# A change to a kernel

A Trainium2 kernel in Tile. Each change is traced through the code before it is run; then its result is given, and at the end why.

## The inputs

From the reference program:

~~~python
D_MODEL = 1024
BATCH = 1
SEQ = 512
DEPTH = 1
CHUNK = 64
Q_BLOCK = 128
EPS = 1e-6
FOX_HEADS = 4
FOX_DIM = 128
GDN_HEADS = 4
GDN_DK = 128
GDN_DV = 128
GDN_CONV = 4
SB_HEADS = 4
SB_DIM = 128
MEM_TOKENS = 256
MEM_HEADS = 4
MEM_DIM = 128
D_FF = 2816
FFN_CONV = 3
N_BRANCH = 3
FOX_W = FOX_HEADS * FOX_DIM
GDN_KW = GDN_HEADS * GDN_DK
GDN_VW = GDN_HEADS * GDN_DV
SB_W = SB_HEADS * SB_DIM
MEM_W = MEM_HEADS * MEM_DIM
IN_SPLITS = (
    FOX_W, FOX_W, FOX_W, FOX_HEADS,
    GDN_KW, GDN_KW, GDN_VW, GDN_HEADS, GDN_HEADS, GDN_VW,
    SB_W, SB_W, SB_W,
    N_BRANCH * D_MODEL,
)
N_IN = sum(IN_SPLITS)
kernel_name = "hybrid_fox_gdn_stickbreak_encoder"
~~~

The reference program's inputs, by name, type and shape:

~~~text
x: float32 [1, 512, 1024]
mem: float32 [1, 256, 1024]
norm_mix: float32 [1, 1024]
w_in: float32 [1, 1024, 8204]
fox_fbias: float32 [1, 4]
fox_qnorm: float32 [1, 128]
fox_knorm: float32 [1, 128]
gdn_conv: float32 [1, 4, 1536]
gdn_a_log: float32 [1, 4]
gdn_dt_bias: float32 [1, 4]
gdn_onorm: float32 [1, 128]
gate_bias: float32 [1, 3072]
w_oa: float32 [1, 512, 1024]
w_ob: float32 [1, 512, 1024]
w_oc: float32 [1, 512, 1024]
w_out: float32 [1, 1024, 1024]
norm_xq: float32 [1, 1024]
norm_mem: float32 [1, 1024]
w_mq: float32 [1, 1024, 512]
w_mkv: float32 [1, 1024, 1024]
mq_norm: float32 [1, 128]
mk_norm: float32 [1, 128]
w_mo: float32 [1, 512, 1024]
norm_ffn: float32 [1, 1024]
w_up: float32 [1, 1024, 5632]
ffn_conv: float32 [1, 3, 5632]
ffn_conv_b: float32 [1, 5632]
w_down: float32 [1, 2816, 1024]
~~~

## The kernel

This version passes the check below.

~~~python
import math
from contextlib import ExitStack
import numpy as np
import concourse.bass as bass
import concourse.tile as tile
from concourse import mybir
F32 = mybir.dt.float32
F32R = mybir.dt.float32r
BF16 = mybir.dt.bfloat16
AF = mybir.ActivationFunctionType
ALU = mybir.AluOpType
AX = mybir.AxisListType
P = 128
DB, MB, GB = 3, 3, 2
WB = (3, 2, 2)
DEFERRED = ("gk", "gq")
CROSS = "k0 q0 k1 q1 w0 k2 q2 w1 k3 q3 w2 w3 v"
ORDER = """K Q N V q R k v p0 F0 p1 F1 f0 S0 p2 S1 F2 p3 f1 e s0 S2 F3 z l f2 n0 n1 S3 n2 n3 n4 n5 f3 s1 s2
s3 n6 a0 a1 n7 c0 y0 y1 y2 y3 c1 b0 b1"""
D = 1024
T = 512
KC = D // P
M = 256
DFF = 2816
NF = DFF // P
H = 4
C = 64
EPS = 1e-6
NEG = -1e30
SCALE = P ** -0.5
COLS = {}
_n = 0
for _name, _w in (("norm_mix", 8), ("norm_mem", 8), ("norm_xq", 8), ("norm_ffn", 8),
                  ("fox_q", 1), ("fox_k", 1), ("mq", 1), ("mk", 1), ("onorm", 1),
                  ("gate_bias", 24), ("gdn_conv", 48), ("ffn_conv", 132), ("ffn_conv_b", 44),
                  ("row_bias", 1), ("row_alog", 1), ("row_sign", 1), ("eps", 1)):
    COLS[_name] = _n
    _n += _w
NCOLS = _n
CONST = {}
_n = 0
for _name, _w in (("ident", P), ("tri", P), ("mask_t", P), ("blk", 4), ("blk_low", 4), ("blk_up", 4)):
    CONST[_name] = (_n, _w)
    _n += _w
NCONST = _n
UNITS = {}
_n = 0
for _name, _w in (("gk", 4), ("gq", 4), ("rows", 1), ("gv", 4), ("f", 12), ("s", 12), ("gate0", 8), ("woa", 4),
                  ("gate2", 8), ("woc", 4), ("gz", 4), ("gate1", 8), ("wob", 4),
                  ("wout", 8), ("mq", 4), ("mk", 4), ("mv", 4), ("mo", 4), ("up", 44), ("down", 22)):
    UNITS[_name] = _n
    _n += _w
NUNITS = _n
def build(nc, tc, ctx, x_t, mem_t, w, cols_d, const_d, unit_d, out_t, dbg=None):
    cp = ctx.enter_context(tc.tile_pool(name="cp", bufs=1))
    wp = ctx.enter_context(tc.tile_pool(name="wp", bufs=3))
    sp = ctx.enter_context(tc.tile_pool(name="sp", bufs=2))
    pd = ctx.enter_context(tc.tile_pool(name="pd", bufs=DB, space=bass.MemoryType.PSUM))
    pm = ctx.enter_context(tc.tile_pool(name="pm", bufs=MB, space=bass.MemoryType.PSUM))
    pg = ctx.enter_context(tc.tile_pool(name="pg", bufs=GB, space=bass.MemoryType.PSUM))
    V, S, G, PE = nc.vector, nc.scalar, nc.gpsimd, nc.tensor
    pool = {}
    def tiles_of(which, tag, bufs, shape=(T,)):
        def alloc(name, dt=F32, n=None):
            return pool[which].tile([P, *(shape if n is None else (n,))], dt, tag=tag, name=name, bufs=bufs)
        return alloc
    work = tiles_of("work", "n", 4)
    awork = tiles_of("work", "w", 8)
    vwork = tiles_of("work", "v", 2)
    gwork = tiles_of("gdn", "gw", 7)
    gkeep = tiles_of("gdn", "gk", 18)
    atile = tiles_of("attn", "a", 16)
    hquad = tiles_of("h", "h", 4, (4, T))
    xquad = tiles_of("late", "xr", 2, (4, T))
    ztile = tiles_of("cross", "z", 18)
    nwork = tiles_of("cross", "zn", 12)
    zquad = tiles_of("cross", "zq", 4, (4, T))
    hidden = tiles_of("hidden", "hid", 2 * NF)
    ptile = tiles_of("pair", "p", 13)
    def dense_ps(name):
        return pd.tile([P, T], F32, tag="d", name=name)
    def misc_ps(name):
        return pm.tile([P, T], F32, tag="m", name=name)
    def gdn_ps(name):
        return pg.tile([P, T], F32, tag="g", name=name)
    def dump(name, ap):
        if dbg is not None and name in dbg:
            nc.sync.dma_start(dbg[name], ap)
    def exp_ln_tables():
        tc.keep_in_program_order(S.preload_act_table_set("natural_log_exp_and_others"))
    def in_one_go(after, tiles, func):
        with tc.issue_after(after.ins), tc.high_priority():
            for t in tiles:
                S.activation(t, t, func)
            exp_ln_tables()
    cols = cp.tile([P, NCOLS], F32, tag="cols", name="cols")
    const = cp.tile([P, NCONST], F32, tag="const", name="const")
    def col(name, i=0, lo=0, hi=P):
        return cols[lo:hi, COLS[name] + i:COLS[name] + i + 1]
    def cst(name):
        o, n = CONST[name]
        return const[:, o:o + n]
    eps = col("eps")
    gains = cols[:, COLS["fox_q"]:COLS["onorm"] + 1]
    ident = cst("ident")
    ones = cp.tile([P, P], F32, tag="ones", name="ones")
    ones_r = cp.tile([P, P], F32R, tag="ones_r", name="ones_r")
    units = {}
    def load_unit(u):
        raw = wp.tile([P, 1024], F32, tag="wraw", name=f"wraw{u}", bufs=WB[0])
        nc.sync.dma_start(raw, w[u])
        return raw
    def split_unit(u):
        raw = units.pop(u) if u in units else load_unit(u)
        hi = wp.tile([P, 1024], F32R, tag="whi", name=f"whi{u}", bufs=WB[1])
        lo = wp.tile([P, 1024], F32R, tag="wlo", name=f"wlo{u}", bufs=WB[2])
        S.activation(hi, raw, AF.Copy)
        V.tensor_tensor(lo, raw, hi.bitcast(F32), ALU.subtract)
        return hi, lo
    def split(src, alloc, name):
        hi = alloc(name + "h", F32R)
        lo = alloc(name + "l", F32R)
        S.activation(hi, src, AF.Copy)
        V.tensor_tensor(lo, src, hi.bitcast(F32), ALU.subtract)
        return hi, lo
    def split_scaled(src, hi, lo, g):
        S.activation(hi, src, AF.Copy, scale=g)
        V.scalar_tensor_tensor(lo, src, g, hi.bitcast(F32), ALU.mult, ALU.subtract)
        return hi, lo
    def mm3(ps, unit, blocks, xs, first, last):
        hi, lo = unit
        for i, (b, (xh, xl)) in enumerate(zip(blocks, xs)):
            PE.matmul(ps, hi[:, b], xh, start=first and i == 0, stop=False)
            PE.matmul(ps, hi[:, b], xl, start=False, stop=False)
        for i, (b, (xh, _)) in enumerate(zip(blocks, xs)):
            PE.matmul(ps, lo[:, b], xh, start=False, stop=last and i == len(xs) - 1)
    def block(i, n=P):
        return slice(i * P, i * P + n)
    def project(u, xs, name, n=T):
        ps = dense_ps(name)
        mm3(ps[:, :n], split_unit(u), [block(k) for k in range(KC)], xs, True, True)
        return ps
    def project_tokens(u, xs, name, nt):
        ps = [dense_ps(f"{name}{t}") for t in range(nt)]
        for g in range(4):
            hi, lo = split_unit(u + g)
            for t in range(nt):
                for q in range(2):
                    kc = 2 * g + q
                    s = slice(q * T, q * T + T)
                    b = slice(t * P, t * P + P)
                    xh, xl = xs[kc][0][:, b], xs[kc][1][:, b]
                    PE.matmul(ps[t], xh, hi[:, s], start=kc == 0, stop=False)
                    PE.matmul(ps[t], xh, lo[:, s], start=False, stop=False)
                    PE.matmul(ps[t], xl, hi[:, s], start=False, stop=kc == KC - 1)
        return ps
    def project_heads(u, ys, name, n=4):
        for g in range(n):
            unit = split_unit(u + g)
            for q in range(2):
                ps = dense_ps(f"{name}{2 * g + q}")
                mm3(ps, unit, [block(4 * q + k) for k in range(4)], ys, True, True)
                yield 2 * g + q, ps
    def rsqrt(ps, name, scale, n=T, work=work):
        a = work(name + "a", F32, n)
        b = work(name + "b", F32, n)
        S.activation(a, ps, AF.Ln, bias=eps, scale=scale)
        S.activation(a, a, AF.Exp, scale=-0.5)
        S.activation(b, a, AF.Square, scale=math.sqrt(scale))
        V.scalar_tensor_tensor(b, ps, EPS / scale, b, ALU.add, ALU.mult)
        V.scalar_tensor_tensor(a, b, -3.0, a, ALU.add, ALU.mult)
        return a
    def head_norm(src, name, scale, n=T, work=work, psum=misc_ps, light=False):
        sq = work(name + "s", F32, n)
        S.activation(sq, src, AF.Square)
        ps = psum(name + "p")
        if light:
            PE.matmul(ps[:, :n], ones, sq, start=True, stop=True)
        else:
            hi, lo = split(sq, lambda name, dt: work(name, dt, n), name)
            PE.matmul(ps[:, :n], ones_r, hi, start=True, stop=False)
            PE.matmul(ps[:, :n], ones_r, lo, start=False, stop=True)
        return rsqrt(ps[:, :n], name, scale, n, work)
    def sum_squares(tiles, name, eng, n=T):
        acc = work(name + "0", F32, n)
        S.activation(acc, tiles[0], AF.Square)
        for i, t in enumerate(tiles[1:]):
            sq = work(f"{name}{i + 1}", F32, n)
            S.activation(sq, t, AF.Square)
            eng.tensor_tensor(acc, acc, sq, ALU.add)
        return acc
    def load_mem(name, alloc):
        out = []
        for k in range(4):
            t = alloc(f"{name}{k}")
            nc.sync.dma_start(t, mem_t[:, k])
            out += [t[:, :M], t[:, M:]]
        return out
    def split_mem(tiles, name, alloc):
        out = []
        for k in range(0, KC, 2):
            hi = alloc(f"{name}h{k}", F32R)
            lo = alloc(f"{name}l{k}", F32R)
            for q in range(2):
                s = slice(q * M, q * M + M)
                out.append(split_scaled(tiles[k + q], hi[:, s], lo[:, s], col("norm_mem", k + q)))
        return out
    def open_pool(name, stack):
        pool[name] = stack.enter_context(tc.tile_pool(name=name, bufs=1))
    open_pool("h", ctx)
    open_pool("work", ctx)
    mixing = ExitStack()
    open_pool("attn", mixing)
    open_pool("pair", mixing)
    gdn_stage = ExitStack()
    open_pool("gdn", gdn_stage)
    nc.sync.dma_start(cols, cols_d)
    hs = []
    for k in range(KC):
        t = ptile(f"x{k}")
        nc.sync.dma_start(t, x_t[:, k])
        hs.append(t)
        if k in (0, 2, 5):
            u = UNITS["gk"] + len(units)
            units[u] = load_unit(u)
    nc.sync.dma_start(const, const_d)
    exp_ln_tables()
    V.tensor_scalar(gains, gains, -0.5, None, ALU.mult)
    G.memset(ones, 1.0)
    V.tensor_copy(ones_r, ones)
    xs, acc = [], None
    for k in range(KC):
        sq = work(f"xsq{k}")
        S.activation(sq, hs[k], AF.Square)
        xs.append(split_scaled(hs[k], gkeep(f"xh{k}", F32R), gkeep(f"xl{k}", F32R), col("norm_mix", k)))
        if acc is not None:
            V.tensor_tensor(sq, sq, acc, ALU.add)
        acc = sq
    ps = misc_ps("xps")
    PE.matmul(ps, ones, acc, start=True, stop=True)
    r_x = cp.tile([P, T], F32, tag="rh", name="r_x")
    V.tensor_scalar(r_x, rsqrt(ps, "rx", 1.0 / D), -0.5, None, ALU.mult)
    gl = cp.tile([P, H, 8], F32, tag="gl", name="gl")
    egl = cp.tile([P, H, 8], F32, tag="egl", name="egl")
    ident_b = cp.tile([P, P], BF16, tag="identb", name="identb")
    V.tensor_copy(ident_b, ident)
    mkt = cp.tile([P, P], BF16, tag="mkt", name="mkt")
    V.tensor_copy(mkt, cst("mask_t"))
    mkt2 = mkt[:, None, :].to_broadcast([P, 4, P])
    def v4(t):
        return t.rearrange("p (a b) -> p a b", a=4)
    def normalize():
        for k in range(KC):
            if k % 4 == 0:
                two = hquad(f"hh{k // 4}", F32R), hquad(f"hl{k // 4}", F32R)
            hi, lo = two[0][:, k % 4], two[1][:, k % 4]
            t = hs[k]
            V.scalar_tensor_tensor(t, t, col("norm_mix", k), r_x, ALU.mult, ALU.mult)
            S.activation(hi, t, AF.Copy)
            V.tensor_tensor(lo, t, hi.bitcast(F32), ALU.subtract)
            hs[k] = hi, lo
    conv = {}
    raws = {}
    def project_conv(g):
        raws[g] = []
        for h in range(H):
            u = UNITS[g] + h
            t = atile(f"{g}u{h}")
            if g in DEFERRED:
                V.tensor_tensor(t, project(u, xs, f"{g}{h}"), r_x, ALU.mult)
            else:
                S.activation(t, project(u, hs, f"{g}{h}"), AF.Copy)
            raws[g].append(t)
    def convolve(g, base):
        conv[g] = cs = [ptile(f"{g}{h}") for h in range(H)]
        for h in range(H):
            t, c, w = raws[g][h], conv[g][h], 4 * (base + h)
            last = S.activation(c, t, AF.Copy, scale=col("gdn_conv", w + 3))
            for i in (1, 2, 3):
                V.scalar_tensor_tensor(c[:, i:], t[:, :T - i], col("gdn_conv", w + 3 - i), c[:, i:], ALU.mult, ALU.add)
        in_one_go(last, cs, AF.Silu)
    R = 96
    rh = rl = None
    rc = cp.tile([P, 4, 3, H], F32, tag="rcol", name="rcol")
    ngc = cp.tile([P, 4, H], F32, tag="ngc", name="ngc")
    beta = cp.tile([P, 4, H], F32, tag="beta", name="beta")
    bege = cp.tile([P, 4, H], F32, tag="bege", name="bege")
    tail = cp.tile([P, 4, H], F32, tag="tail", name="tail")
    def scalars():
        nonlocal rh, rl
        ps = dense_ps("rows")
        mm3(ps[:R, :], split_unit(UNITS["rows"]), [block(k, R) for k in range(KC)], hs, True, True)
        u1 = work("rows_u")
        u2 = work("rows_e")
        msk = work("rows_m")
        ncoef = cp.tile([P, 1], F32, tag="ncoef", name="ncoef")
        G.memset(msk[0:32], 1.0)
        G.memset(msk[32:64], 0.0)
        G.memset(msk[64:96], 1.0)
        G.memset(msk[64:96, 0::C], 0.0)
        V.tensor_scalar(u1[:R], ps[:R, :], col("row_bias", 0, 0, R), col("row_sign", 0, 0, R), ALU.add, ALU.mult)
        S.activation(u2[:R], u1[:R], AF.Abs)
        S.activation(u2[:R], u2[:R], AF.Exp, scale=-1.0)
        S.activation(u2[:R], u2[:R], AF.Ln, bias=1.0)
        V.scalar_tensor_tensor(u1[:R], u1[:R], 0.0, u2[:R], ALU.max, ALU.add)
        S.activation(ncoef[:R], col("row_alog", 0, 0, R), AF.Exp)
        V.tensor_scalar(u1[:R], u1[:R], ncoef[:R], -1.0, ALU.mult, ALU.mult)
        rows = work("rows")
        V.tensor_tensor_scan(rows[:R], msk[:R], u1[:R], 0.0, ALU.mult, ALU.add)
        dump("rows", rows[:R])
        rh = cp.tile([P, T], F32R, tag="rh", name="rh")
        rl = cp.tile([P, T], F32R, tag="rl", name="rl")
        S.activation(rh[:R], rows[:R], AF.Copy)
        V.tensor_tensor(rl[:R], rows[:R], rh[:R].bitcast(F32), ALU.subtract)
        ps = misc_ps("rcol")
        for t in range(4):
            PE.transpose(ps[:, t * R:t * R + R], rows[:R, t * P:t * P + P], ident[:R, :R])
        V.tensor_copy(rc, ps[:, :4 * R].rearrange("p (a b c) -> p a b c", a=4, b=3)[:, :, :, :H])
        V.tensor_scalar(ngc, rc[:, :, 2], -1.0, None, ALU.mult)
        S.activation(beta, rc[:, :, 1], AF.Exp)
        V.tensor_tensor(bege, rc[:, :, 1], rc[:, :, 2], ALU.add)
        S.activation(bege, bege, AF.Exp)
    def select(ps, kind, h, stop=True):
        sel = sp.tile([P, P], F32R, tag="sel", name=f"sel_{kind}{h}")
        def unit(r):
            return ident[:R, r:r + 1].to_broadcast([R, P])
        if kind == "-c":
            V.tensor_scalar(sel[:R], unit(h), -1.0, None, ALU.mult)
        else:
            V.tensor_copy(sel[:R], unit(64 + h))
        PE.matmul(ps, sel[:R], rh[:R], start=True, stop=False)
        PE.matmul(ps, sel[:R], rl[:R], start=False, stop=stop)
    def blocks(name):
        return gwork(name).rearrange("p (a b) -> p a b", a=16)
    comp = blocks("comp")
    comp_low = blocks("comp_low")
    G.memset(comp_low, 0.0)
    atts = [gkeep(f"att{i}") for i in range(2)]
    prep = []
    def prep_head(h):
        cq, ck, cv = (conv[g][h] for g in ("gq", "gk", "gv"))
        rk = head_norm(ck, f"gkn{h}", 1.0, work=gwork, psum=gdn_ps, light=True)
        V.scalar_tensor_tensor(ck, ck, -0.5, rk, ALU.mult, ALU.mult)
        rq = head_norm(cq, f"gqn{h}", 1.0, work=gwork, psum=gdn_ps, light=True)
        V.scalar_tensor_tensor(cq, cq, -0.5 * SCALE, rq, ALU.mult, ALU.mult)
        q, k = cq, ck
        pt = gdn_ps(f"pt{h}")
        select(pt, "g", h)
        qg = gkeep(f"qg{h}")
        S.activation(qg, pt, AF.Exp)
        V.tensor_copy(gl[:, h, :], pt[:, C - 1::C])
        PE.matmul(v4(pt), ident_b, mkt2, start=False, stop=True, skip_group_check=True)
        et = gwork(f"et{h}")
        for t in range(4):
            s = slice(t * P, t * P + P)
            S.activation(et[:, s], pt[:, s], AF.Exp, bias=ngc[:, t, h:h + 1])
        S.activation(egl[:, h, :], gl[:, h, :], AF.Exp)
        for f in range(2):
            b = slice(f * C, f * C + C)
            V.tensor_tensor(tail[b, :, h], gl[b, h, f::2], rc[b, :, 2, h], ALU.subtract)
        S.activation(tail[:, :, h], tail[:, :, h], AF.Exp)
        pk = gdn_ps(f"pk{h}")
        pq = gdn_ps(f"pq{h}")
        for t in range(4):
            s = slice(t * P, t * P + P)
            PE.matmul(pk[:, s], k[:, s], k[:, s], start=True, stop=True)
            PE.matmul(pq[:, s], k[:, s], q[:, s], start=True, stop=True)
        hh = slice(4 * h, 4 * h + 4)
        for m in range(4):
            b = slice(m * 32, m * 32 + 32)
            V.tensor_tensor(comp[b, hh, :], v4(pk)[b, :, b], v4(et)[b, :, b], ALU.mult)
            if m % 2 == 0:
                c = slice(m * 32 + 32, m * 32 + 64)
                V.tensor_tensor(comp_low[b, hh, :], v4(pk)[b, :, c], v4(et)[b, :, c], ALU.mult)
        att = atts[h // 2][:, h % 2 * 256:h % 2 * 256 + 256].rearrange("p (a b) -> p a b", a=4)
        for f in range(2):
            b = slice(f * C, f * C + C)
            V.tensor_tensor(att[b], v4(pq)[b, :, b], v4(et)[b, :, b], ALU.mult)
        pkt = gdn_ps(f"pkt{h}")
        pvt = gdn_ps(f"pvt{h}")
        kb = gkeep(f"kb{h}")
        kt = gkeep(f"kt{h}")
        vb = gkeep(f"vb{h}")
        for t in range(4):
            s = slice(t * P, t * P + P)
            PE.transpose(pkt[:, s], k[:, s], ident)
            PE.transpose(pvt[:, s], cv[:, s], ident)
        for dst, src, c in ((kb, pkt, bege), (kt, pkt, tail), (vb, pvt, beta)):
            V.tensor_tensor(v4(dst), v4(src), c[:, :, h:h + 1].to_broadcast([P, 4, P]), ALU.mult)
        V.tensor_tensor(qg, q, qg, ALU.mult)
        prep.append((kb, kt, vb, qg, att))
    inverse = []
    bup = cp.tile([P, 4, H, 4], F32, tag="bup", name="bup")
    def eliminate():
        low = [ptile(f"low{f}").rearrange("p (j i) -> p j i", j=32) for f in range(2)]
        inv = gwork("inv")
        nc.scalar.dma_start(inv, unit_d)
        inv = inv.rearrange("p (i c) -> p i c", i=32)
        for f in range(2):
            s = slice(16 * f, 16 * f + 16)
            V.transpose(low[f].rearrange("p j i -> p i j"),
                        comp[:, :, None, s].to_broadcast([P, 16, 2, 16]).rearrange("p h c i -> p i h c"))
        bl = cp.tile([P, 32], F32, tag="bl", name="bl")
        V.transpose(bl, beta.rearrange("p t h -> p h t")[:, :, :, None].to_broadcast([P, H, 4, 2]))
        for f in range(2):
            V.tensor_tensor(low[f], low[f], bl[:, None, 16 * f:16 * f + 16].to_broadcast([P, 32, 16]), ALU.mult)
        V.tensor_tensor(bup, beta[:, :, :, None].to_broadcast([P, 4, H, 4]),
                        cst("blk_up")[:, None, None, :].to_broadcast([P, 4, H, 4]), ALU.mult)
        for j in range(31):
            n, m = 31 - j, j // 2 + 1
            t = gwork(f"tmp{j}")[:, :n * m].rearrange("p (a b) -> p a b", a=n)
            for f in range(2):
                a, b = max(j + 1, 16 * f), 16 * f + 16
                if a < b:
                    V.tensor_tensor(t[:, a - j - 1:b - j - 1], low[f][:, j, a - 16 * f:, None].to_broadcast([P, b - a, m]),
                                    inv[:, j, None, :m].to_broadcast([P, b - a, m]), ALU.mult)
            V.tensor_tensor(inv[:, j + 1:, :m], inv[:, j + 1:, :m], t, ALU.subtract)
        xcomp = blocks("xcomp")
        ycomp = blocks("ycomp")
        inverse[:] = xcomp, ycomp
        V.transpose(xcomp.rearrange("p h (c e) -> p c h e", e=2), inv.rearrange("p i c -> p c i"))
        V.transpose(ycomp, xcomp)
    def expand(dst, src, blk, h):
        G.tensor_tensor(dst.rearrange("p (t m c) -> p t m c", t=4, m=4),
                        src[:, 4 * h:4 * h + 4, None, :].to_broadcast([P, 4, 4, 32]),
                        cst(blk)[:, None, :, None].to_broadcast([P, 4, 4, 32]), ALU.mult)
    gdn = []
    def last_level():
        xcomp, ycomp = inverse
        bts, ys = [], []
        for h in range(H):
            bts.append(gwork(f"bt{h}"))
            expand(bts[h], comp_low, "blk_low", h)
        ps = gdn_ps("t1p")
        for h in range(H):
            for t in range(4):
                o = (4 * h + t) * 32
                PE.matmul(ps[:, o:o + 32], bts[h][:, t * P:t * P + P], xcomp[:, 4 * h + t], start=True, stop=True)
        for h in range(H):
            ys.append(gwork(f"y{h}"))
            expand(ys[h], ycomp, "blk", h)
            V.tensor_tensor(bts[h].rearrange("p (t m c) -> p t m c", t=4, m=4),
                            ps[:, h * P:h * P + P].rearrange("p (t c) -> p t c", t=4)[:, :, None, :].to_broadcast([P, 4, 4, 32]),
                            bup[:, :, h, :, None].to_broadcast([P, 4, 4, 32]), ALU.mult)
        ps = gdn_ps("yp")
        for h in range(H):
            for t in range(4):
                o = (4 * h + t) * 32
                PE.matmul(ps[:, o:o + 32], bts[h][:, t * P:t * P + P], ycomp[:, 4 * h + t], start=True, stop=True)
        for h in range(H):
            for m in (0, 2):
                b = slice(m * 32, m * 32 + 32)
                S.activation(v4(ys[h])[b, :, m * 32 + 32:m * 32 + 64],
                             ps[b, h * P:h * P + P].rearrange("p (t c) -> p t c", t=4), AF.Copy, scale=-1.0)
        for h in range(H):
            kb, kt, vb, qg, att = prep[h]
            y = ys[h]
            dump(f"y{h}", y)
            pu = gdn_ps(f"pu{h}")
            pw = gdn_ps(f"pw{h}")
            for t in range(4):
                s = slice(t * P, t * P + P)
                PE.matmul(pu[:, s], y[:, s], vb[:, s], start=True, stop=True)
                PE.matmul(pw[:, s], kb[:, s], y[:, s], start=True, stop=True)
            S.activation(vb, pu, AF.Copy)
            S.activation(kb, pw, AF.Copy)
            gdn.append((vb, kb, qg, att, kt))
    st = [None] * H
    def scan(n):
        t, f = divmod(n, 2)
        b = slice(f * C, f * C + C)
        s = slice(t * P, t * P + P)
        cc = slice(n * C, n * C + C)
        sts = gwork(f"st{n}")
        vns = gwork(f"vn{n}")
        for h in range(H):
            u, wt, qg, att, kt = gdn[h]
            ps = gdn_ps(f"sc{n}{h}")
            if n:
                vn = vns[:, h * P:h * P + P]
                PE.matmul(ps[b, :P], wt[:, cc], st[h], start=True, stop=True)
                V.tensor_tensor(vn[b], u[b, s], ps[b, :P], ALU.subtract)
                vnb = vn[b]
                PE.matmul(ps[:, 256:256 + C], st[h], qg[:, cc], start=True, stop=False)
            else:
                vnb = u[b, s]
            PE.matmul(ps[:, 256:256 + C], vnb, att[b, t], start=n == 0, stop=True)
            S.activation(qg[:, cc], ps[:, 256:256 + C], AF.Copy)
            if n < 7:
                PE.matmul(ps[:, P:2 * P], kt[b, s], vnb, start=True, stop=True)
                s2 = sts[:, h * P:h * P + P]
                if n:
                    V.scalar_tensor_tensor(s2, st[h], egl[:, h, n:n + 1], ps[:, P:2 * P], ALU.mult, ALU.add)
                else:
                    V.tensor_copy(s2, ps[:, P:2 * P])
                st[h] = s2
    def qkv_head(u, h, name, norm, alloc):
        out = alloc(h)
        for which in range(2):
            ps = project(u + 3 * h + which, hs, f"{name}{which}{h}")
            t = out[which]
            if norm is None:
                S.activation(t, ps, AF.Copy, scale=1.0 if which else SCALE)
            else:
                S.activation(t, ps, AF.Copy)
                r = head_norm(t, f"{name}n{which}{h}", 1.0 / P)
                V.scalar_tensor_tensor(t, t, col(norm[which]), r, ALU.mult, ALU.mult)
        ps = project(u + 3 * h + 2, hs, f"{name}v{h}")
        t = vwork(f"{name}vt{h}")
        S.activation(t, ps, AF.Copy)
        ps = misc_ps(f"{name}vp{h}")
        for j in range(4):
            s = slice(j * P, j * P + P)
            PE.transpose(ps[:, s], t[:, s], ident)
        S.activation(out[2], ps, AF.Copy)
        return out
    def packed(name, kinds):
        out, half = [], None
        for i, dt in enumerate(kinds):
            a, c = awork(f"{name}{i}0", dt), awork(f"{name}{i}2", dt)
            if half is None or half[0] != dt:
                t = awork(f"{name}{i}1", dt)
                b, half = t[:, :256], (dt, t[:, 256:])
            else:
                b, half = half[1], None
            out.append([a[:, 384:], b, a[:, :384], c])
        return out
    ya = []
    fox = [None] * H
    def fox_head(h):
        fq, fk, fv = fox[h]
        pc = misc_ps(f"fc{h}")
        select(pc, "-c", h)
        dms, pts = packed(f"fd{h}", (F32, F32))
        for i, dm in enumerate(dms):
            S.activation(dm, pc[:, :P * (i + 1)], AF.Identity, bias=rc[:, i, 0, h:h + 1])
            G.affine_select(dm[:, i * P:], dm[:, i * P:], [[-1, P]], ALU.is_ge, NEG, base=0, channel_multiplier=1)
        out = misc_ps(f"fo{h}")
        for i, dm in enumerate(dms):
            n = P * (i + 1)
            q = slice(i * P, i * P + P)
            ps = misc_ps(f"fs{h}{i}")
            PE.matmul(ps[:, :n], fq[:, q], fk[:, :n], start=True, stop=True)
            V.scalar_tensor_tensor(dm, ps[:, :n], SCALE, dm, ALU.mult, ALU.add)
            mx = sp.tile([P, 2], F32, tag="mx", name=f"fm{h}{i}", bufs=4)
            V.tensor_reduce(mx[:, 0:1], dm, AX.X, ALU.max, negate=True)
            S.activation(dm, dm, AF.Exp, bias=mx[:, 0:1], accum_out=mx[:, 1:2])
            V.reciprocal(mx[:, 1:2], mx[:, 1:2])
            V.tensor_scalar(dm, dm, mx[:, 1:2], None, ALU.mult)
            ps = misc_ps(f"fT{h}{i}")
            for j in range(i + 1):
                s = slice(j * P, j * P + P)
                PE.transpose(ps[:, s], dm[:, s], ident)
            pt = pts[i]
            if i % 2:
                S.activation(pt, ps[:, :n], AF.Copy)
            else:
                V.tensor_copy(pt, ps[:, :n])
            for j in range(i + 1):
                PE.matmul(out[:, q], fv[:, j * P:j * P + P], pt[:, j * P:j * P + P], start=j == 0, stop=j == i)
        ya.append(split(out, atile, f"ya{h}"))
    def fox_tiles(h):
        return [atile(f"f{i}{h}") for i in range(3)]
    def fox_qkv(h):
        fox[h] = qkv_head(UNITS["f"], h, "f", ("fox_q", "fox_k"), fox_tiles)
    mixed = []
    def mix(b, wo, ys, halves=(0, 1)):
        for half in halves:
            gate = [ptile(f"gate{b}{half}{i}") for i in range(4)]
            for i in range(4):
                m = 4 * half + i
                ps = project(UNITS[f"gate{b}"] + m, hs, f"g{b}{m}")
                last = S.activation(gate[i], ps, AF.Identity, bias=col("gate_bias", 8 * b + m))
            in_one_go(last, gate, AF.Sigmoid)
            for i, ps in project_heads(UNITS[wo] + 2 * half, ys, f"{wo}{half}", 2):
                m = 4 * half + i
                V.tensor_tensor(gate[i], gate[i], ps, ALU.mult)
                if len(mixed) < KC:
                    mixed.append(gate[i])
                else:
                    V.tensor_tensor(mixed[m], mixed[m], gate[i], ALU.add)
    tri_r = cp.tile([P, 2, P], F32R, tag="tri_r", name="tri_r")
    V.tensor_copy(tri_r[:, 0], cst("tri"))
    V.tensor_scalar(tri_r[:, 1], ones, -1.0, None, ALU.mult)
    yc = []
    stick = [None] * H
    def stick_head(h):
        sq, sk, sv = stick[h]
        e_t, h_t, a_t = (t[::-1] for t in packed(f"s{h}", (F32R, F32R, F32)))
        later = []
        for j in range(3, -1, -1):
            n = T - j * P
            ps = misc_ps(f"sz{h}{j}")[:, :n]
            PE.matmul(ps, sk[:, j * P:j * P + P], sq[:, j * P:], start=True, stop=True)
            e, eh, ef = e_t[j], h_t[j], a_t[j]
            S.activation(ef, ps, AF.Abs)
            S.activation(ef, ef, AF.Exp, scale=-1.0)
            S.activation(ef, ef, AF.Ln, bias=1.0)
            V.scalar_tensor_tensor(ef, ps, 0.0, ef, ALU.max, ALU.add)
            G.affine_select(ef[:, :P], ef[:, :P], [[1, P]], ALU.is_gt, 0.0, base=0, channel_multiplier=-1)
            S.activation(eh, ef, AF.Copy)
            V.tensor_tensor(e, ef, eh.bitcast(F32), ALU.subtract)
            PE.matmul(ps, tri_r[:, 0], eh, start=False, stop=False, skip_group_check=True)
            PE.matmul(ps, tri_r[:, 0], e, start=False, stop=not later, skip_group_check=True)
            for i, (o, lh, ll) in enumerate(later):
                o -= j * P
                PE.matmul(ps[:, o:], tri_r[:, 1], lh, start=False, stop=False, skip_group_check=True)
                PE.matmul(ps[:, o:], tri_r[:, 1], ll, start=False, stop=i == len(later) - 1, skip_group_check=True)
            later.append((j * P, eh, e))
            aj = a_t[j]
            S.activation(aj, ps, AF.Exp)
            G.affine_select(aj[:, :P], aj[:, :P], [[1, P]], ALU.is_gt, 0.0, base=0, channel_multiplier=-1)
        ps = misc_ps(f"so{h}")
        for j in range(4):
            s = slice(j * P, j * P + P)
            PE.matmul(ps[:, j * P:], sv[:, s], a_t[j], start=j == 0, stop=j == 3)
        yc.append(split(ps, atile, f"yc{h}"))
    def stick_tiles(h):
        return [ptile(f"s{i}{h}") for i in range(3)]
    def stick_qkv(h):
        stick[h] = qkv_head(UNITS["s"], h, "s", None, stick_tiles)
    sz, yb = [], []
    def silu_gate():
        sz.extend(atile(f"sz{h}") for h in range(H))
        for h in range(H):
            ps = project(UNITS["gz"] + h, hs, f"gz{h}")
            last = S.activation(sz[h], ps, AF.Copy)
        in_one_go(last, sz, AF.Silu)
    def delta_out(h):
        o = gdn[h][2]
        dump(f"oT{h}", o)
        r = head_norm(o, f"on{h}", 1.0 / P)
        V.tensor_tensor(r, r, sz[h], ALU.mult)
        y = vwork(f"yb{h}")
        V.scalar_tensor_tensor(y, o, col("onorm"), r, ALU.mult, ALU.mult)
        yb.append(split(y, atile, f"yb{h}"))
    for step in ORDER.split():
        step, h = step[0], int(step[1:] or 0)
        {"p": prep_head, "F": fox_qkv, "f": fox_head, "S": stick_qkv, "s": stick_head, "n": scan,
         "e": lambda h: eliminate(), "l": lambda h: last_level(),
         "K": lambda h: project_conv("gk"), "Q": lambda h: project_conv("gq"), "V": lambda h: project_conv("gv"),
         "k": lambda h: convolve("gk", 4), "q": lambda h: convolve("gq", 0), "v": lambda h: convolve("gv", 8),
         "N": lambda h: normalize(), "R": lambda h: scalars(), "z": lambda h: silu_gate(),
         "a": lambda h: mix(0, "woa", ya, (h,)), "c": lambda h: mix(2, "woc", yc, (h,)),
         "y": delta_out, "b": lambda h: mix(1, "wob", yb, (h,))}[step](h)
    gdn_stage.close()
    ms = []
    for m in range(KC):
        dump(f"mixed{m}", mixed[m])
        if m % 4 == 0:
            hi4, lo4 = hquad(f"msh{m}", F32R), hquad(f"msl{m}", F32R)
        hi, lo = hi4[:, m % 4], lo4[:, m % 4]
        S.activation(hi, mixed[m], AF.Copy)
        V.tensor_tensor(lo, mixed[m], hi.bitcast(F32), ALU.subtract)
        ms.append((hi, lo))
    mixing.close()
    open_pool("late", ctx)
    cross = ExitStack()
    open_pool("cross", cross)
    xr = []
    for i in range(2):
        t = xquad(f"xr{i}")
        nc.sync.dma_start(t, x_t[:, 4 * i:4 * i + 4])
        xr += [t[:, m] for m in range(4)]
    mem_sb = load_mem("mem_sb", ztile)
    quad = []
    def residual(ps, x_in, m, name, gain, acc, alloc):
        V.tensor_tensor(x_in, ps, x_in, ALU.add)
        sq = work(f"{name}s{m}")
        S.activation(sq, x_in, AF.Square)
        if acc is not None:
            V.tensor_tensor(sq, sq, acc, ALU.add)
        if m % 4 == 0:
            quad[:] = [alloc(f"{name}h{m}", F32R), alloc(f"{name}l{m}", F32R)]
        return split_scaled(x_in, quad[0][:, m % 4], quad[1][:, m % 4], col(gain, m)), sq
    xs_mem = split_mem(mem_sb, "mem", ztile)
    acc = sum_squares(mem_sb, "memq", V, M)
    ps = misc_ps("memps")
    PE.matmul(ps[:, :M], ones, acc, start=True, stop=True)
    for t in range(2):
        PE.matmul(ps[:, M + t:M + t + 1], acc[:, t * P:t * P + P], ones[:, 0:1], start=True, stop=True)
    r_mem = ztile("r_mem")
    V.tensor_scalar(r_mem[:, :M + 2], rsqrt(ps[:, :M + 2], "rmem", 1.0 / D, M + 2), -0.5, None, ALU.mult)
    acc = None
    xq = []
    for m in range(KC):
        ps = project(UNITS["wout"] + m, ms, f"wo{m}")
        s, acc = residual(ps, xr[m], m, "xq", "norm_xq", acc, zquad)
        dump(f"x2{m}", xr[m])
        xq.append(s)
    x2 = xr
    ps = misc_ps("xqps")
    PE.matmul(ps, ones, acc, start=True, stop=True)
    r_xq = cp.tile([P, T], F32, tag="rh", name="r_xq")
    V.tensor_scalar(r_xq, rsqrt(ps, "rxq", 1.0 / D), -0.5, None, ALU.mult)
    def memory_key(h):
        ps = project(UNITS["mk"] + h, xs_mem, f"mk{h}", M)
        if h % 2 == 0:
            mem_k.append(ztile(f"memk{h}"))
        kn = mem_k[h // 2][:, h % 2 * M:h % 2 * M + M]
        V.tensor_tensor(kn, ps[:, :M], r_mem[:, :M], ALU.mult)
        r = head_norm(kn, f"mkn{h}", 1.0 / P, M, work=nwork, light=True)
        V.scalar_tensor_tensor(kn, kn, col("mk"), r, ALU.mult, ALU.mult)
    def memory_query(h):
        ps = project(UNITS["mq"] + h, xq, f"mq{h}")
        q = ztile(f"mqT{h}")
        V.tensor_tensor(q, ps, r_xq, ALU.mult)
        r = head_norm(q, f"mqn{h}", 1.0 / P, work=nwork, light=True)
        V.scalar_tensor_tensor(q, q, col("mq"), r, ALU.mult, ALU.mult)
        qs.append(q)
    def memory_weights(h):
        halves = []
        k = mem_k[h // 2][:, h % 2 * M:h % 2 * M + M]
        for g in range(2):
            ps = misc_ps(f"msc{h}{g}").rearrange("p (a b) -> p a b", a=2)
            p = nwork(f"mp{h}{g}").rearrange("p (a b) -> p a b", a=2)
            mx = sp.tile([P, 4], F32, tag="mx", name=f"mm{h}{g}", bufs=4)
            for i in range(2):
                PE.matmul(ps[:, i], qs[h][:, (2 * g + i) * P:(2 * g + i) * P + P], k, start=True, stop=True)
            V.tensor_reduce(mx[:, 0:2], ps, AX.X, ALU.max)
            V.tensor_scalar(mx[:, 0:2], mx[:, 0:2], -SCALE, None, ALU.mult)
            for i in range(2):
                S.activation(p[:, i], ps[:, i], AF.Exp, bias=mx[:, i:i + 1], scale=SCALE, accum_out=mx[:, 2 + i:3 + i])
            V.reciprocal(mx[:, 2:4], mx[:, 2:4])
            for i in range(2):
                V.tensor_scalar(p[:, i], p[:, i], mx[:, 2 + i:3 + i], None, ALU.mult)
            ps = gdn_ps(f"mT{h}{g}").rearrange("p (a b) -> p a b", a=2)
            for i in range(2):
                for j in range(2):
                    PE.transpose(ps[:, j, i * P:i * P + P], p[:, i, j * P:j * P + P], ident)
            pt = awork(f"mpt{h}{g}")
            S.activation(pt, ps.rearrange("p a b -> p (a b)"), AF.Copy)
            halves.append(pt)
        pts.append(halves)
    def memory_values():
        for t, ps in enumerate(project_tokens(UNITS["mv"], xs_mem, "mv", 2)):
            v = vwork(f"memv{t}")
            S.activation(v, ps, AF.Copy, scale=r_mem[:, M + t:M + t + 1])
            mem_v.append(v)
    mem_k, mem_v, qs, pts = [], [], [], []
    for step in CROSS.split():
        {"k": memory_key, "q": memory_query, "w": memory_weights, "v": lambda h: memory_values()}[step[0]](int(step[1:] or 0))
    ym = []
    for h in range(H):
        ps = dense_ps(f"mo{h}")
        for g in range(2):
            for j in range(2):
                PE.matmul(ps[:, g * 256:g * 256 + 256], mem_v[j][:, h * P:h * P + P], pts[h][g][:, j * 256:j * 256 + 256],
                          start=j == 0, stop=j == 1)
        ym.append(split(ps, ztile, f"ym{h}"))
    acc = None
    x3, xf = x2, []
    for m, ps in project_heads(UNITS["mo"], ym, "wmo"):
        s, acc = residual(ps, x2[m], m, "xf", "norm_ffn", acc, hquad)
        dump(f"x3{m}", x3[m])
        xf.append(s)
    ps = misc_ps("xfps")
    PE.matmul(ps, ones, acc, start=True, stop=True)
    r_f = cp.tile([P, T], F32, tag="rl", name="r_f")
    V.tensor_scalar(r_f, rsqrt(ps, "rf", 1.0 / D), -0.5, None, ALU.mult)
    cross.close()
    open_pool("hidden", ctx)
    hid = []
    for m in range(NF):
        ab = []
        for z in range(2):
            j = m + NF * z
            ps = project(UNITS["up"] + 2 * m + z, xf, f"up{j}")
            u = awork(f"u{j}")
            V.tensor_tensor(u, ps, r_f, ALU.mult)
            c = awork(f"uc{j}")
            S.activation(c, u, AF.Identity, bias=col("ffn_conv_b", j), scale=col("ffn_conv", 3 * j + 2))
            for s in (1, 2):
                V.scalar_tensor_tensor(c[:, s:], u[:, :T - s], col("ffn_conv", 3 * j + 2 - s), c[:, s:], ALU.mult, ALU.add)
            ab.append(c)
        S.activation(ab[0], ab[0], AF.Silu)
        V.tensor_tensor(ab[1], ab[0], ab[1], ALU.mult)
        hid.append(split(ab[1], hidden, f"hid{m}"))
    unit = None
    for m in range(KC):
        ps = dense_ps(f"dn{m}")
        k = 0
        while k < NF:
            c = m * NF + k
            if c % 8 == 0:
                unit = split_unit(UNITS["down"] + c // 8)
            n = min(8 - c % 8, NF - k)
            mm3(ps, unit, [block(c % 8 + i) for i in range(n)], hid[k:k + n], k == 0, k + n == NF)
            k += n
        o = awork(f"out{m}")
        V.tensor_tensor(o, ps, x3[m], ALU.add)
        nc.sync.dma_start(out_t[m], o)
def constants():
    i = np.arange(P)
    c = np.zeros((P, NCONST), np.float32)
    def put(name, a):
        o = CONST[name][0]
        c[:, o:o + P] = a
    put("ident", np.eye(P))
    put("tri", np.where(i[:, None] >= i[None, :], -1.0, 0.0))
    same = i[:, None] // C == i[None, :] // C
    put("mask_t", np.where(same & (i[None, :] >= i[:, None]), 0.0, NEG))
    o = CONST["blk"][0]
    c[:, o:o + 4] = i[:, None] // 32 == np.arange(4)[None, :]
    o = CONST["blk_low"][0]
    c[:, o:o + 4] = (i[:, None] // 32 + 1 == np.arange(4)[None, :]) & (i[:, None] // 32 % 2 == 0)
    o = CONST["blk_up"][0]
    c[:, o:o + 4] = (i[:, None] // 32 == 1 + np.arange(4)[None, :]) & (i[:, None] // 32 % 2 == 1)
    return c
def unit_columns():
    i = np.arange(P)
    return (np.arange(32)[None, :, None] == 2 * np.arange(16)[None, None, :] + (i % 2)[:, None, None]).reshape(P, T).astype(np.float32)
def layout(inputs):
    f = np.float32
    g = {k: np.asarray(v) for k, v in inputs.items()}
    def tiles(a, n):
        k, m = a.shape
        t = a.reshape(k // P, P, m // P, P).transpose(2, 0, 1, 3).reshape(-1, 8, P, P)
        t = t.transpose(0, 2, 1, 3).reshape(-1, P, 1024)
        assert t.shape[0] == n, t.shape
        return t
    def tokens(a):
        return a.reshape(4, 2, P, 512).transpose(0, 2, 1, 3).reshape(4, P, 1024)
    def by_head(a):
        return tiles(a, 12).reshape(3, H, P, 1024).transpose(1, 0, 2, 3).reshape(12, P, 1024)
    wi = g["w_in"][0]
    w = np.empty((NUNITS, P, 1024), f)
    def put(name, t):
        w[UNITS[name]:UNITS[name] + t.shape[0]] = t
    put("mk", tiles(g["w_mkv"][0][:, :512], 4))
    put("mv", tokens(g["w_mkv"][0][:, 512:]))
    put("gq", tiles(wi[:, 1540:2052], 4))
    put("gk", tiles(wi[:, 2052:2564], 4))
    put("gv", tiles(wi[:, 2564:3076], 4))
    put("gz", tiles(wi[:, 3084:3596], 4))
    put("f", by_head(wi[:, :1536]))
    put("s", by_head(wi[:, 3596:5132]))
    for b in range(3):
        put(f"gate{b}", tiles(wi[:, 5132 + 1024 * b:5132 + 1024 * (b + 1)], 8))
    put("woa", tiles(g["w_oa"][0], 4))
    put("wob", tiles(g["w_ob"][0], 4))
    put("woc", tiles(g["w_oc"][0], 4))
    put("wout", tiles(g["w_out"][0], 8))
    put("mq", tiles(g["w_mq"][0], 4))
    put("mo", tiles(g["w_mo"][0], 4))
    up = tiles(g["w_up"][0], 44)
    put("up", up.reshape(2, NF, P, 1024).transpose(1, 0, 2, 3).reshape(44, P, 1024))
    put("down", tiles(g["w_down"][0], 22))
    ws = np.zeros((P, KC, P), f)
    for r, c in ((0, 1536), (32, 3076), (64, 3080)):
        ws[:, :, r:r + 4] = wi[:, c:c + 4].reshape(KC, P, 4).transpose(1, 0, 2)
    put("rows", ws.reshape(1, P, 1024))
    cols = np.zeros((P, NCOLS), f)
    def pc(name, a):
        a = a.reshape(-1, P).T
        cols[:, COLS[name]:COLS[name] + a.shape[1]] = a
    for n in ("norm_mix", "norm_mem", "norm_xq", "norm_ffn", "gate_bias", "ffn_conv_b"):
        pc(n, g[n][0])
    pc("fox_q", g["fox_qnorm"][0])
    pc("fox_k", g["fox_knorm"][0])
    pc("mq", g["mq_norm"][0])
    pc("mk", g["mk_norm"][0])
    pc("onorm", g["gdn_onorm"][0])
    pc("gdn_conv", g["gdn_conv"][0].reshape(4, 12, P).transpose(1, 0, 2))
    pc("ffn_conv", g["ffn_conv"][0].reshape(3, 44, P).transpose(1, 0, 2))
    o = COLS["row_bias"]
    cols[0:4, o] = g["fox_fbias"][0]
    cols[64:68, o] = g["gdn_dt_bias"][0]
    cols[64:68, COLS["row_alog"]] = g["gdn_a_log"][0]
    o = COLS["row_sign"]
    cols[0:64, o] = -1.0
    cols[64:96, o] = 1.0
    cols[:, COLS["eps"]] = EPS
    x_t = np.ascontiguousarray(g["x"][0].T.reshape(KC, P, T).transpose(1, 0, 2))
    mem_t = np.ascontiguousarray(g["mem"][0].T.reshape(4, 2, P, M).transpose(2, 0, 1, 3).reshape(P, 4, T))
    return {"x_t": x_t, "mem_t": mem_t, "w": w, "cols": cols, "const": constants(), "unit": unit_columns()}
def kernel(**inputs):
    import concourse.bacc as bacc
    from concourse.bass_utils import run_bass_kernel_spmd
    arrays = layout(inputs)
    nc = bacc.Bacc("TRN2", target_bir_lowering=False, num_devices=1)
    args = [nc.dram_tensor(n, a.shape, F32, kind="ExternalInput").ap() for n, a in arrays.items()]
    out = nc.dram_tensor("out", (KC, P, T), F32, kind="ExternalOutput").ap()
    with tile.TileContext(nc, schedule_with_timeline_sim=True) as tc, ExitStack() as ctx:
        build(nc, tc, ctx, *args, out)
    r = run_bass_kernel_spmd(nc, [arrays], core_ids=[0])
    o = np.asarray(r.results[0]["out"]).reshape(D, T)
    return np.ascontiguousarray(o.T)[None]
~~~

## The check

Each version is built for the chip and then run in the instruction-level simulator with its race detector on. The run must end, and the outputs must be finite and agree with the reference within bounds. A version can fail by a data race, a semaphore race, a deadlock, NaN or inf, wrong values, a read of memory that it has not written, or a refusal by the build. The simulator fills memory that was never written with NaN and refuses most reads of bytes that still belong to an earlier tile. Tile gives a tile its slot at its first write; tiles of one tag take their slots in the order in which the code first writes them, while other ready work may be reordered; a deadlock over slots is found when the kernel is built.

## Change 1, to the kernel above

~~~diff
--- before.py
+++ after.py
@@ -13,6 +13,7 @@
 P = 128
 DB, MB, GB = 3, 3, 2
 WB = (3, 2, 2)
+FYP = (6, 12, 11)
 DEFERRED = ("gk", "gq")
 CROSS = "k0 q0 k1 q1 w0 k2 q2 w1 k3 q3 w2 w3 v"
 ORDER = """K Q N V q R k v p0 F0 p1 F1 f0 S0 p2 S1 F2 p3 f1 e s0 S2 F3 z l f2 n0 n1 S3 n2 n3 n4 n5 f3 s1 s2
@@ -69,14 +70,15 @@
     vwork = tiles_of("work", "v", 2)
     gwork = tiles_of("gdn", "gw", 7)
     gkeep = tiles_of("gdn", "gk", 18)
-    atile = tiles_of("attn", "a", 16)
+    ftile = tiles_of("attn", "f", FYP[0])
+    ytile = tiles_of("attn", "y", FYP[1])
     hquad = tiles_of("h", "h", 4, (4, T))
     xquad = tiles_of("late", "xr", 2, (4, T))
     ztile = tiles_of("cross", "z", 18)
     nwork = tiles_of("cross", "zn", 12)
     zquad = tiles_of("cross", "zq", 4, (4, T))
     hidden = tiles_of("hidden", "hid", 2 * NF)
-    ptile = tiles_of("pair", "p", 13)
+    ptile = tiles_of("pair", "p", FYP[2])
     def dense_ps(name):
         return pd.tile([P, T], F32, tag="d", name=name)
     def misc_ps(name):
@@ -265,7 +267,7 @@
         raws[g] = []
         for h in range(H):
             u = UNITS[g] + h
-            t = atile(f"{g}u{h}")
+            t = ytile(f"{g}u{h}")
             if g in DEFERRED:
                 V.tensor_tensor(t, project(u, xs, f"{g}{h}"), r_x, ALU.mult)
             else:
@@ -558,9 +560,9 @@
                 V.tensor_copy(pt, ps[:, :n])
             for j in range(i + 1):
                 PE.matmul(out[:, q], fv[:, j * P:j * P + P], pt[:, j * P:j * P + P], start=j == 0, stop=j == i)
-        ya.append(split(out, atile, f"ya{h}"))
+        ya.append(split(out, ytile, f"ya{h}"))
     def fox_tiles(h):
-        return [atile(f"f{i}{h}") for i in range(3)]
+        return [ftile(f"f{i}{h}") for i in range(3)]
     def fox_qkv(h):
         fox[h] = qkv_head(UNITS["f"], h, "f", ("fox_q", "fox_k"), fox_tiles)
     mixed = []
@@ -614,14 +616,14 @@
         for j in range(4):
             s = slice(j * P, j * P + P)
             PE.matmul(ps[:, j * P:], sv[:, s], a_t[j], start=j == 0, stop=j == 3)
-        yc.append(split(ps, atile, f"yc{h}"))
+        yc.append(split(ps, ytile, f"yc{h}"))
     def stick_tiles(h):
         return [ptile(f"s{i}{h}") for i in range(3)]
     def stick_qkv(h):
         stick[h] = qkv_head(UNITS["s"], h, "s", None, stick_tiles)
     sz, yb = [], []
     def silu_gate():
-        sz.extend(atile(f"sz{h}") for h in range(H))
+        sz.extend(ytile(f"sz{h}") for h in range(H))
         for h in range(H):
             ps = project(UNITS["gz"] + h, hs, f"gz{h}")
             last = S.activation(sz[h], ps, AF.Copy)
@@ -633,7 +635,7 @@
         V.tensor_tensor(r, r, sz[h], ALU.mult)
         y = vwork(f"yb{h}")
         V.scalar_tensor_tensor(y, o, col("onorm"), r, ALU.mult, ALU.mult)
-        yb.append(split(y, atile, f"yb{h}"))
+        yb.append(split(y, ytile, f"yb{h}"))
     for step in ORDER.split():
         step, h = step[0], int(step[1:] or 0)
         {"p": prep_head, "F": fox_qkv, "f": fox_head, "S": stick_qkv, "s": stick_head, "n": scan,
~~~

### Trace

1. Hunks in order:
   - `FYP = (6, 12, 11)` adds three slot counts.
   - `atile` (tag "a", 16 slots, pool "attn") is replaced by `ftile` (tag "f", 6) and `ytile` (tag "y", 12), in the same pool.
   - `ptile` (tag "p", pool "pair") falls from 13 to 11.
   - `project_conv` raws move to "y".
   - `ya` splits move to "y".
   - `fox_tiles` moves to "f".
   - `yc` splits move to "y".
   - `sz` moves to "y".
   - `yb` splits move to "y".
   - No shape, PSUM tag, instruction or index changes.

2. Space and names. Each tile is [P, 512] of 4 bytes, 2 KiB per partition. Before, 16 + 13 = 29 slots; after, 6 + 12 + 11 = 29, so the sum is unchanged. `FYP` is defined at module level before `build`. No use of `atile` is left: `project_conv`, `fox_head`, `fox_tiles`, `stick_head`, `silu_gate` and `delta_out` were all altered. Dtypes and engines stay the same, so operand legality is unaffected.

3. Tag "f", 6 slots. The relevant order is F0 F1 f0 F2 f1 F3 f2 f3. F0 and F1 fill 6. f0 reads the last of F0's three, so F2 takes those. f1 frees F1's three for F3. The peak is 6. Does f0 itself need a slot of "f"? No: `packed` uses `awork`, and the result goes to `ytile`. This tag suffices, provided each fox head can finish its reads.

4. Tag "p", 11 slots, first trips. x0..x7 take 8. `normalize` (N) reads each for the last time at `S.activation(hi, t, AF.Copy)` and the following subtract, so they come free before q needs them. Convolve q, k and v then write gq0-3, gk0-3, gv0-3: 12 tiles on 11 slots. gv3's first write, the `last = S.activation(c, t, AF.Copy, ...)` of h = 3, needs one of the earlier 11 freed.
   - Who frees one? `prep_head(0)`. gq0 is last read by `V.tensor_tensor(qg, q, qg, ALU.mult)`, and gk0 by the `pkt` transposes. Neither needs gv0 as data.
   - gv0 does need gv3: its Silu sits in `with tc.issue_after(after.ins)`, behind gv3's copy. So only gq0 or gk0 can help, by running p0's part ahead of gv3's copy.
   - p0's ScalarE work would then pass the `tc.keep_in_program_order(S.preload_act_table_set(...))` that closes convolve v. Whether that call holds every ScalarE instruction in place is not in the printed lines. If it does, this is a cycle; if not, p0 can run early. The place stays open and is not needed below if a firmer fault exists.

5. Tag "y", 12 slots, early. The raws gk, gq, gv take 12 in K, Q, V. `convolve` reads each for the last time in its third multiply-add, so q, k and v free all of them (v only once step 4's point is passed). The first later user is `ya0` in f0.

6. Tag "y", middle. First writes in code order after the raws:
   - f0: ya0h, ya0l (2 live)
   - f1: ya1h, ya1l (4)
   - s0: yc0h, yc0l (6)
   - z: sz0..sz3 (10)
   - f2: ya2h, ya2l (12)
   - f3: ya3h, ya3l (14 wanted)

   The tag is full at ya2. Can anything free a slot before ya3h is written?

7. Candidate ya0-2. Their reader is `mix(0, "woa", ya, ...)`, through `project_heads`, which has `mm3(ps, unit, ..., ys, True, True)` over all four heads. The first loop of `mm3` uses xh and xl of heads 0..3, the second uses xh again, all accumulating in one PSUM tile. Head 3's matmuls need ya3. Four units times two (halves 0 and 1, n = 2) give 8 such groups, and ya0l is read in each, the eighth included. With `DB = 3` dense tiles, at most three groups can be open while stalled on ya3. No ya tile is released.

8. Candidate yc0. It is read by `mix(2, "woc", yc, ...)`, whose groups likewise take all four yc heads. yc1..yc3 are "y" tiles written after ya3, so yc0 stays.

9. Candidate sz0..3. They are read by `V.tensor_tensor(r, r, sz[h], ALU.mult)` in `delta_out`, where r comes from `head_norm(o, f"on{h}", 1.0 / P)` with the default `psum=misc_ps`. The scans n6 and n7 use `gdn_ps` and `gwork`, not "y", so o might become ready early. Can "on0p" get a slot in tag "m" (`MB = 3`)? First writes of one tag follow code order, so it comes after fo3 and after everything in s1, s2, s3: the sz{h}{j} scores, so1, so2, so3.

10. Tag "m" by hand. fo3 is written by f3's matmuls and is read only by `split(out, ytile, "ya3")`. That split cannot write ya3h, so fo3 holds slot 1. s1 passes its score tiles through the other two; then so1 is written, read only by `split(ps, ytile, "yc1")`, whose tiles stand behind ya3: so1 holds slot 2. s2's scores pass one by one through the last slot (each is freed by `S.activation(aj, ps, AF.Exp)`), then so2 takes slot 3 and also cannot be split. s3's first score tile finds none free. Therefore so3 and on0p are never written, sz0 is never released, and ya3h never gets its slot. The cycle is ya3h → sz0's release → on0p → the head-3 score tile in "m" → release of fo3, so1 or so2 → ya3h or a "y" tile after it.

11. Would reordering open it? fo3, so1 and so2 must precede on0p in the same tag, and so3 too: four tiles that cannot be freed, on three slots. No choice of ready work changes that count.

12. Does the count disagree with the passing kernel? There, tag "a" has 16. At ya3 the F3 tiles have been read, so 12 + 2 = 14 fit, and yc1 makes 16. yc2 waits, but ya0-3 are complete, so a0 and a1 can run on "d" and "p" and release eight tiles. fo3 and so1 are already free in "m", so so2 and so3 do not fill it. The old size crosses this point; 12 does not.

13. The `yb` writes come after the blocked ones. No access is redirected to live bytes, so no race or stale read is seen.

14. Weighing: the "p" squeeze of step 4 is a possible stall that rests on an unprinted rule. The "y"/"m" cycle is certain on every schedule. Both are slot deadlocks, which the build finds while allocating, before any value is computed. The forecast is a deadlock found at build, at the latest at ya3.

Verdict before the run: it deadlocks (chance of passing: 3 in 100).

### Result

The version deadlocked.

~~~text
DeadlockException: Deadlock detected!
Tile ya3h_3056 (needed by I-3058, InstActivation from kernel.py::125) is waiting for a slot of tag 'y' of pool 'attn' (bufs=12); all of that tag's slots are held by sz0_2333, sz1_2334, sz2_2335, sz3_2336, ya0h_1282, ya0l_1283, ya1h_1879, ya1l_1880, ya2h_2667, ya2l_2668, yc0h_2083, yc0l_2084.
Tile whi41_3549 (needed by I-3551, InstActivation from kernel.py::119) is waiting for a slot of tag 'whi' of pool 'wp' (bufs=2); all of that tag's slots are held by whi45_3476, whi46_3510.
Tile wraw44_3643 (needed by I-3644, InstDMACopy from kernel.py::113) is waiting for a slot of tag 'wraw' of pool 'wp' (bufs=3); all of that tag's slots are held by wraw41_3547, wraw42_3579, wraw43_3611.
Tile woa03_3528 (needed by I-3529, InstMatmult from kernel.py::135) is waiting for a slot of tag 'd' of pool 'pd' (bufs=3); all of that tag's slots are held by woa00_3480, woa01_3494, woa02_3514.
Tile sz33_3230 (needed by I-3231, InstMatmult from kernel.py::596) is waiting for a slot of tag 'm' of pool 'pm' (bufs=3); all of that tag's slots are held by fo3_2995, so1_3132, so2_3213.
If the tiles on a line above must be live at the same time, raise bufs= for their tag or give some of them another tag.
  line 886, in kernel: with tile.TileContext(nc, schedule_with_timeline_sim=True) as tc, ExitStack() as ctx:
~~~

## Trying a fix

Step 10 found it: ya3h waits on the twelve full "y" slots, and fo3_2995, so1_3132, so2_3213 fill "m" before sz33_3230. Later outputs need drained "f" slots. Also 11 "p" slots cannot hold eight mixed tiles plus four gates in c0, whose Sigmoids follow the fourth copy.

~~~diff
--- before.py
+++ after.py
@@ -14,5 +14,5 @@
 DB, MB, GB = 3, 3, 2
 WB = (3, 2, 2)
-FYP = (6, 12, 11)
+FYP = (6, 11, 12)
 DEFERRED = ("gk", "gq")
 CROSS = "k0 q0 k1 q1 w0 k2 q2 w1 k3 q3 w2 w3 v"
@@ -268,5 +268,5 @@
         for h in range(H):
             u = UNITS[g] + h
-            t = ytile(f"{g}u{h}")
+            t = (ftile if g == "gv" else ytile)(f"{g}u{h}")
             if g in DEFERRED:
                 V.tensor_tensor(t, project(u, xs, f"{g}{h}"), r_x, ALU.mult)
@@ -561,5 +561,5 @@
             for j in range(i + 1):
                 PE.matmul(out[:, q], fv[:, j * P:j * P + P], pt[:, j * P:j * P + P], start=j == 0, stop=j == i)
-        ya.append(split(out, ytile, f"ya{h}"))
+        ya.append(split(out, ytile if h < 2 else ftile, f"ya{h}"))
     def fox_tiles(h):
         return [ftile(f"f{i}{h}") for i in range(3)]
@@ -617,5 +617,5 @@
             s = slice(j * P, j * P + P)
             PE.matmul(ps[:, j * P:], sv[:, s], a_t[j], start=j == 0, stop=j == 3)
-        yc.append(split(ps, ytile, f"yc{h}"))
+        yc.append(split(ps, ytile if h < 1 else ftile, f"yc{h}"))
     def stick_tiles(h):
         return [ptile(f"s{i}{h}") for i in range(3)]
~~~

The sum stays 29. Raws take 8 "y" and 4 "f" slots. Before a1, "y" holds ya0, ya1, yc0 and sz, 10 of 11; "f" holds ya2, ya3, yc1, exactly 6. After a1, yc2 and yc3 fit there; so2 and so3 leave one "m" slot. The "yb" writes peak at 10. Twelve "p" slots hold the convolutions and c0 exactly. The tight "f" and "p" counts are the remaining risk, judged small. Chance of passing: 88 in 100.

The patched version passed the check.

The run confirms that the four edits together close the fault for the check; the patched version was not run on a chip. It does not show that `FYP[2]` had to rise from 11 to 12: the c0 count is reasoned, and no hunk was run alone. The patch cures the slot cycle. It gives up one of the two "p" slots saved and the separation of fox tiles from outputs. By the same count, 10 "y" and 13 "p" slots should also do, but that split was not run.

## Why change 1 failed

The rule that decides the case comes from the check's statement: a slot is given at first write, and tiles of one tag are first written in code order. A tag therefore needs room for each new tile, unless the last reader of some holder can run without that tile or any that stands behind it. In the kernel before the change, fox tiles already read lent their room in the shared tag, so ya3 fitted.

A second count is bound by the code, though no run has shown it. `in_one_go(last, gate, AF.Sigmoid)` puts the four Sigmoids of a half behind the last gate's copy, so all four gates of c0 must be live at once, beside the eight in `mixed`. That makes 12 tiles of "p", where the change left 11 slots and the kernel before it had 13.

On a chip. The build stops while the instructions are being ordered, so no program exists and nothing reaches a chip.

The trace in hindsight. Steps 6 to 11 decided it, and they hold. Step 4 looked at the twelve conv tiles on 11 "p" slots and left the place open, since it rested on left-out behaviour of `keep_in_program_order`. The build got past it to ya3h, and no "p" tile is among the waiters, so it did not block there.

The firmer squeeze on "p" stands later, in c0, and the trace did not count it. The patched version has 12 "p" slots, enough for both places. Step 12's account of the 16-slot kernel agrees with its pass; its slot holders were not printed.

To carry over. When one shared tag is split into smaller ones, list the long-lived tiles of each new tag in first-write order. At the first tile beyond `bufs`, check whether any holder's last reader can run without that tile or any that stands behind it, following the PSUM slots that the reader itself needs. Carry the count to the end of the tag's life, since a first deadlock can hide a later one.
